# A change to a kernel

A Trainium2 kernel in Tile. Each change is traced through the code before it is run; then its result is given, and at the end why.

## The inputs

From the reference program:

~~~python
D_MODEL = 1024
BATCH = 1
SEQ = 256
DEPTH = 1
D_MIX = D_MODEL
D_POOL = D_MIX // 2
D_ATTN = D_MIX - D_POOL
POOL_WINDOWS = (2, 4, 8, 16)
N_POOL_GROUPS = len(POOL_WINDOWS)
POOL_GROUP_DIM = D_POOL // N_POOL_GROUPS
HEAD_DIM = 64
N_HEADS = D_ATTN // HEAD_DIM
DILATION_PAIRS = ((128, 1), (512, 4), (2048, 16))
Q_BLOCK = 128
D_PROJ_IN = D_POOL + 3 * D_ATTN
D_FF = 2816
N_MOD = 9
EPS = 1e-6
kernel_name = "hybrid_pool_dilated_attn_macaron_block"
_drawn_inputs = setup_inputs
def setup_inputs(seed: int = 0) -> dict:
    key = jax.random.key(seed)
    ks = jax.random.split(key, 20)
    f32 = jnp.float32
    L, D = DEPTH, D_MODEL
    def nrm(k, shape, fan_in, mult=1.0):
        return jax.random.normal(k, shape, f32) * (mult * fan_in ** -0.5)
    def gain(k, shape):
        return 1.0 + 0.05 * jax.random.normal(k, shape, f32)
    return {
        "x": jax.random.normal(ks[0], (BATCH, SEQ, D), f32),
        "c": jax.random.normal(ks[1], (BATCH, D), f32),
        "w_ada": nrm(ks[2], (L, D, N_MOD * D), D, 0.5),
        "b_ada": 0.02 * jax.random.normal(ks[3], (L, N_MOD * D), f32),
        "g_ffn1": gain(ks[4], (L, D)),
        "w1_gate": nrm(ks[5], (L, D, D_FF), D),
        "w1_up": nrm(ks[6], (L, D, D_FF), D),
        "w1_down": nrm(ks[7], (L, D_FF, D), D_FF),
        "g_mix": gain(ks[8], (L, D)),
        "w_in": nrm(ks[9], (L, D, D_PROJ_IN), D),
        "w_pool": nrm(ks[10], (L, N_POOL_GROUPS, POOL_GROUP_DIM, POOL_GROUP_DIM), POOL_GROUP_DIM),
        "pool_scale": gain(ks[11], (L, D_POOL)),
        "w_out": nrm(ks[12], (L, D_MIX, D), D_MIX),
        "g_ffn2": gain(ks[13], (L, D)),
        "w2_gate": nrm(ks[14], (L, D, D_FF), D),
        "w2_up": nrm(ks[15], (L, D, D_FF), D),
        "w2_down": nrm(ks[16], (L, D_FF, D), D_FF),
        "g_final": gain(ks[17], (D,)),
    }
def setup_inputs(seed=0):
    import zlib
    import numpy as np
    out = dict(_drawn_inputs(seed))
    spreads = {}
    factors = {'b_ada': 2.884, 'g_ffn1': 7.643, 'g_mix': 5.079, 'pool_scale': 5.448, 'g_ffn2': 7.552}
    for name, (base, spread) in spreads.items():
        noise = np.random.default_rng([zlib.crc32(name.encode()), seed]).standard_normal(out[name].shape)
        drawn = base * np.exp(spread * noise) if base else spread * noise
        out[name] = jnp.asarray(drawn.astype(out[name].dtype))
    for name, factor in factors.items():
        out[name] = (out[name] * factor).astype(out[name].dtype)
    return out
~~~

## The kernel

This version passes the check below.

~~~python
from contextlib import ExitStack
import numpy as np
import concourse.bass as bass
import concourse.tile as tile
from concourse import mybir
from concourse.bass import ts
from concourse.masks import make_identity
from concourse._compat import with_exitstack
F32 = mybir.dt.float32
F32R = mybir.dt.float32r
AF = mybir.ActivationFunctionType
ALU = mybir.AluOpType
AX = mybir.AxisListType
P = 128
S = 256
NT = S // P
D = 1024
KD = D // P
DFF = 2816
NCH = DFF // 256
NMOD = 9
HEADS = 8
DH = 64
WINDOWS = (2, 4, 8, 16)
EPS = 1e-6
SH1, SC1, GT1, SH2, SC2, GT2, SH3, SC3, GT3 = range(NMOD)
LEAD = 4
HOLD = 4
AHEAD = 5
URGENT = 400
WOUT = (2, 3, 0, 1)
ADA = -100
RAW = 4
PARTS = 11
def plan():
    def pairs(m):
        return [("ada", (m * KD + 2 * i, m * KD + 2 * i + 1)) for i in range(KD // 2)]
    def both(sc, sh):
        return [("ada", (sc * KD + j, sh * KD + j)) for j in range(KD)]
    def ffn(f, first):
        units = []
        for ci in range(first, NCH):
            units += [("gu", (f, ci, 0)), ("gu", (f, ci, 1))]
            if 0 < ci < NCH - HOLD + 1:
                units.append(("down", (f, ci - 1)))
        return units + [("down", (f, ci)) for ci in range(NCH - HOLD, NCH)]
    def weave(main, extra, start, stop):
        out, done = [], 0
        for i, u in enumerate(main):
            out.append(u)
            upto = min(max(i + 1 - start, 0), stop - start) * len(extra) // (stop - start)
            out += extra[done:upto]
            done = max(done, upto)
        return out
    order = []
    lead, third = both(SC1, SH1), both(SC3, SH3)
    for j in range(KD):
        order += [lead[j], ("lead", (0, j))]
    f1 = ffn(0, LEAD)
    f1 = f1[:2] + [("down", (0, ci)) for ci in range(LEAD - 1)] + f1[2:]
    order += weave(f1, pairs(GT1) + both(SC2, SH2) + pairs(GT2), 2, len(f1) - 4)
    mix = [("win", (ci, h)) for ci in (1, 2, 3, 0) for h in range(2)] + [("wout", i) for i in WOUT]
    order += weave(mix, third, 4, 10)
    f2 = ffn(1, 0)
    order += weave(f2, pairs(GT3), 8, len(f2) - 8)
    return order
def pack(inp):
    def f(name):
        return np.asarray(inp[name])
    adaT = f("w_ada")[0].T.reshape(NMOD * KD, P, D)
    gu, down = [], []
    for i in (1, 2):
        g = f(f"w{i}_gate")[0].reshape(KD, P, NCH, 256)
        u = f(f"w{i}_up")[0].reshape(KD, P, NCH, 256)
        gu.append(np.stack([g, u], axis=3))
        down.append(f(f"w{i}_down")[0].reshape(NCH, 2, P, D))
    win = f("w_in")[0].reshape(2, 4, P, 4, 512)
    wout = f("w_out")[0].reshape(4, 2, P, D)
    order = plan()
    w = np.empty((len(order), P, 2048), np.float32)
    for i, (kind, a) in enumerate(order):
        if kind == "ada":
            w[i].reshape(P, 2, D)[:] = adaT[list(a)].transpose(1, 0, 2)
        elif kind == "lead":
            w[i].reshape(P, LEAD, 2, 256)[:] = gu[a[0]][a[1], :, :LEAD]
        elif kind == "gu":
            w[i].reshape(P, 4, 2, 256)[:] = gu[a[0]][4 * a[2]:4 * a[2] + 4, :, a[1]].transpose(1, 0, 2, 3)
        elif kind == "down":
            w[i].reshape(P, 2, D)[:] = down[a[0]][a[1]].transpose(1, 0, 2)
        elif kind == "win":
            w[i].reshape(P, 4, 512)[:] = win[a[1], :, :, a[0]].transpose(1, 0, 2)
        else:
            w[i].reshape(P, 2, D)[:] = wout[a].transpose(1, 0, 2)
    vec = np.concatenate([
        f("b_ada")[0].reshape(NMOD * KD, P).T,
        f("g_ffn1")[0].reshape(KD, P).T,
        f("g_mix")[0].reshape(KD, P).T,
        f("g_ffn2")[0].reshape(KD, P).T,
        f("pool_scale")[0].reshape(4, P).T,
    ], axis=1)
    x = f("x")[0].reshape(NT, P, D).transpose(1, 0, 2).reshape(P, NT * D)
    wpool = f("w_pool")[0].transpose(1, 0, 2).reshape(P, 4 * P)
    return {
        "w": w, "vec": np.ascontiguousarray(vec), "x": np.ascontiguousarray(x),
        "c": np.ascontiguousarray(f("c")), "gf": np.ascontiguousarray(f("g_final")).reshape(1, D),
        "wpool": np.ascontiguousarray(wpool), "band": band(), "bias": bias_table(),
    }
def band():
    t = np.arange(S)
    out = np.zeros((P, 4, 2 * P + 16), np.float32)
    for g, win in enumerate(WINDOWS):
        cnt = np.minimum(t + 1, win).astype(np.float64)
        d = t[None, :] - t[:, None]
        b = np.where((d >= 0) & (d < win), 1.0 / cnt[None, :], 0.0) - (d == 0)
        out[:, g, :P + 16] = b[:P, :P + 16]
        out[:, g, P + 16:] = b[P:, P:]
    return out
def bias_table():
    d = P + np.arange(P)[:, None] - np.arange(S)[None, :]
    cnt = (d <= 128).astype(int) + (d % 4 == 0) + (d % 16 == 0)
    ok = (d >= 0) & (cnt > 0)
    out = np.empty((P, HEADS, S), np.float32)
    for h in range(HEADS):
        slope = 2.0 ** -(8.0 * (h + 1) / HEADS)
        out[:, h] = np.where(ok, slope * d - np.log(np.maximum(cnt, 1)), 1e30)
    return out.reshape(P, HEADS * S)
@with_exitstack
def block_kernel(ctx, tc, w, vec, x, c, gf, wpool, bandd, biasd, out):
    nc = tc.nc
    order = plan()
    const = ctx.enter_context(tc.tile_pool(name="const", bufs=1))
    rawp = ctx.enter_context(tc.tile_pool(name="rawp", bufs=RAW))
    hip = ctx.enter_context(tc.tile_pool(name="hip", bufs=PARTS))
    lop = ctx.enter_context(tc.tile_pool(name="lop", bufs=PARTS))
    npool = ctx.enter_context(tc.tile_pool(name="npool", bufs=3))
    work = ctx.enter_context(tc.tile_pool(name="work", bufs=2))
    dram = ctx.enter_context(tc.tile_pool(name="dram", bufs=1, space=bass.MemoryType.DRAM))
    accp = ctx.enter_context(tc.tile_pool(name="accp", bufs=4, space=bass.MemoryType.PSUM))
    psp = ctx.enter_context(tc.tile_pool(name="psp", bufs=4, space=bass.MemoryType.PSUM))
    mm = nc.tensor.matmul
    urgent = lambda: tc.high_priority(offset=URGENT)
    ffn1_pool = tc.tile_pool(name="ffn1", bufs=1, reuse_waits="tile")
    fp = [ffn1_pool.__enter__()]
    h = const.tile([P, NT * D], F32, name="h")
    crow = work.tile([P, D], F32, name="crow", tag="gt", bufs=1)[0:1, :]
    vecs = const.tile([P, vec.shape[1]], F32, name="vecs")
    nc.sync.dma_start(h[:, 0:D], x[:, 0:D])
    nc.scalar.dma_start(crow, c)
    nc.sync.dma_start(h[:, D:2 * D], x[:, D:2 * D])
    nc.scalar.dma_start(vecs, vec)
    G1, PS = NMOD * KD, NMOD * KD + 3 * KD
    mod = const.tile([P, NMOD * KD], F32, name="mod")
    acol = const.tile([P, 3 * KD], F32, name="acol")
    ident = const.tile([P, P], F32, name="ident")
    make_identity(nc, ident)
    gains = const.tile([P, 3 * KD], F32, name="gains")
    mhalf = const.tile([P, 1], F32, name="mhalf")
    nc.gpsimd.memset(mhalf, -0.5)
    deps = const.tile([P, 1], F32, name="deps")
    nc.gpsimd.memset(deps, D * EPS)
    ones = const.tile([1, P], F32, name="ones")
    nc.vector.memset(ones, 1.0)
    cb = const.tile([P, D], F32, name="cb")
    pos = [0]
    ready = {}
    done_mod = set()
    place = {u: i for i, u in enumerate(order)}
    def fetch():
        i = pos[0]
        pos[0] += 1
        kind, a = order[i]
        raw = rawp.tile([P, 2048], F32, name=f"raw{i}", tag="raw")
        nc.sync.dma_start(raw, w[i])
        if kind == "ada":
            with tc.high_priority(offset=ADA if i >= 2 * KD else 0):
              for s, m in enumerate(a):
                nc.vector.tensor_tensor_reduce(
                    raw[:, ts(s, D)], raw[:, ts(s, D)], cb, 1.0, vecs[:, m:m + 1], ALU.mult, ALU.add, mod[:, m:m + 1])
                done_mod.add(m)
            return
        his, los = [], []
        for s in range(2):
            hi = hip.tile([P, 1024], F32R, name=f"hi{i}_{s}", tag="hi")
            lo = lop.tile([P, 1024], F32R, name=f"lo{i}_{s}", tag="lo")
            n = 1024 // (2 if i == 1 else 1)
            for o in range(0, 1024, n):
                src = raw[:, s * 1024 + o:s * 1024 + o + n]
                nc.scalar.copy(hi[:, o:o + n], src)
                nc.vector.tensor_tensor(lo[:, o:o + n], src, hi[:, o:o + n].bitcast(F32), ALU.subtract)
            his.append(hi)
            los.append(lo)
        ready[(kind, a)] = (his, los)
    def cols(halves, i):
        return halves[i // 2][:, ts(i % 2, 512)]
    def want(kind, a):
        i = place[(kind, a)]
        n = sum(1 for k, _ in order[i + 1:pos[0]] if k != "ada") if pos[0] > i else -1
        while pos[0] < len(order) and n < AHEAD:
            n += order[pos[0]][0] != "ada"
            fetch()
        return ready[(kind, a)]
    def split(hi_ap, lo_ap, src):
        nc.scalar.copy(hi_ap, src)
        nc.vector.tensor_tensor(lo_ap, src, hi_ap.bitcast(F32), ALU.subtract)
    def rstd(t, tag):
        ss = work.tile([P, 2], F32, name=f"ss{tag}", tag="ss")
        for b in range(2):
            sq = work.tile([P, 512], F32, name=f"sq{tag}{b}", tag="t2", bufs=3)
            nc.scalar.activation(sq, h[:, t * D + b * 512:t * D + b * 512 + 512], AF.Square, accum_out=ss[:, b:b + 1])
            if b == 0:
                nc.gpsimd.tensor_tensor(ss[:, 0:1], ss[:, 0:1], deps, ALU.add)
        v = work.tile([P, 1], F32, name=f"v{tag}", tag="v")
        nc.gpsimd.tensor_tensor(v, ss[:, 0:1], ss[:, 1:2], ALU.add)
        r = work.tile([P, 1], F32, name=f"r{tag}", tag="r")
        nc.gpsimd.tensor_tensor(r, v, mhalf, ALU.pow)
        return r
    def turn(src, name):
        pt = psp.tile([P, 4, P], F32, name=name, tag="ps")
        for i in range(4):
            nc.tensor.transpose(pt[:, i, :], src[:, ts(i, P)], ident)
        return pt
    def new_n(tag):
        return (npool.tile([P, KD, P], F32R, name=f"nh{tag}", tag="nh"),
                npool.tile([P, KD, P], F32R, name=f"nl{tag}", tag="nl"))
    def norm_mod(t, which, shm, tag):
        r = rstd(t, tag)
        nh, nl = new_n(tag)
        for b in range(2):
            xs = work.tile([P, 512], F32, name=f"xs{tag}{b}", tag="t2", bufs=3)
            nc.scalar.activation(xs, h[:, t * D + b * 512:t * D + b * 512 + 512], AF.Copy, scale=r)
            pt = turn(xs, f"xt{tag}{b}")
            n32 = work.tile([P, 4, P], F32, name=f"n32{tag}{b}", tag="t2", bufs=3)
            for i in range(4):
                j = 4 * b + i
                a, s = acol[:, which * KD + j:which * KD + j + 1], mod[:, shm * KD + j:shm * KD + j + 1]
                if b == 0:
                    nc.scalar.activation(n32[:, i, :], pt[:, i, :], AF.Identity, bias=s, scale=a)
                else:
                    nc.vector.tensor_scalar(n32[:, i, :], pt[:, i, :], a, s, ALU.mult, ALU.add)
            split(nh[:, 4 * b:4 * b + 4, :], nl[:, 4 * b:4 * b + 4, :], n32)
        return nh, nl
    def scale_cols(which, scm, lo=0, hi=KD):
        assert all(m * KD + j in done_mod for j in range(lo, hi) for m in (scm, scm - 1))
        nc.vector.scalar_tensor_tensor(
            acol[:, which * KD + lo:which * KD + hi], mod[:, scm * KD + lo:scm * KD + hi], 1.0,
            gains[:, which * KD + lo:which * KD + hi], ALU.add, ALU.mult)
    def gate_rows(gtm, factor):
        assert all(gtm * KD + j in done_mod for j in range(KD))
        pt = psp.tile([KD, P], F32, name=f"gp{gtm}", tag="ps")
        nc.tensor.transpose(pt, mod[:, ts(gtm, KD)], ident)
        sb = work.tile([KD, P], F32, name=f"gs{gtm}", tag="gs", bufs=1)
        nc.scalar.activation(sb, pt, AF.Copy, scale=factor)
        d = dram.tile([KD, P], F32, name=f"gd{gtm}", tag=f"gd{gtm}")
        nc.scalar.dma_start(d, sb)
        g = work.tile([P, D], F32, name=f"gt{gtm}", tag="gt", bufs=1)
        nc.scalar.dma_start(g, d.rearrange("(o a) b -> o (a b)", o=1).to_broadcast([P, D]))
        return g
    def residual(t, accs, g, tag):
        for b in range(2):
            tmp = work.tile([P, 512], F32, name=f"res{tag}{t}{b}", tag="t2", bufs=3)
            nc.vector.tensor_tensor(tmp, accs[b], g[:, ts(b, 512)], ALU.mult)
            hs = h[:, t * D + b * 512:t * D + b * 512 + 512]
            nc.vector.tensor_tensor(hs, hs, tmp, ALU.add)
    def gemm(ps, nh, nl, k, whi, wlo, first, last):
        mm(ps, nh[:, k, :], whi, start=first, stop=False)
        mm(ps, nl[:, k, :], whi, start=False, stop=False)
        mm(ps, nh[:, k, :], wlo, start=False, stop=last)
    def ffn_chunk(f, ci, n, t):
        ps = psp.tile([P, 512], F32, name=f"gu{f}_{ci}_{t}", tag="ps")
        for hf in range(2):
            hi, lo = want("gu", (f, ci, hf))
            for k in range(4):
                gemm(ps, n[t][0], n[t][1], 4 * hf + k, cols(hi, k), cols(lo, k),
                     hf == 0 and k == 0, hf == 1 and k == 3)
        return ps
    def swiglu(f, ci, t, ps, pr=None):
        with urgent():
            sg = fp[0].tile([P, 256], F32, name=f"sg{f}_{ci}_{t}", tag="sg", bufs=2)
            nc.scalar.activation(sg, ps[:, 0:256], AF.Silu)
            if pr is None:
                pr = fp[0].tile([P, 256], F32, name=f"pr{f}_{ci}_{t}", tag="pr", bufs=4)
            nc.vector.tensor_tensor(pr, sg, ps[:, 256:512], ALU.mult)
        return pr
    def hidden_t(f, ci, t, pr):
        pt = psp.tile([P, 2, P], F32, name=f"ht{f}_{ci}_{t}", tag="ps")
        for i in range(2):
            nc.tensor.transpose(pt[:, i, :], pr[:, ts(i, P)], ident)
        hh = fp[0].tile([P, 2, P], F32R, name=f"hh{f}_{ci}_{t}", tag="hh", bufs=8)
        hl = fp[0].tile([P, 2, P], F32R, name=f"hl{f}_{ci}_{t}", tag="hl", bufs=8)
        with urgent():
            split(hh, hl, pt)
        return hh, hl
    def down(f, ci, t, hid, accs, banks=(0, 1)):
        hi, lo = want("down", (f, ci))
        hh, hl = hid
        for k in range(2):
            first, last = ci == 0 and k == 0, ci == NCH - 1 and k == 1
            for (a, ww, st, sp) in ((hh, hi, first, False), (hl, hi, False, False), (hh, lo, False, last)):
                for b in banks:
                    mm(accs[b], a[:, k, :], cols(ww, 2 * k + b), start=st, stop=sp)
    def new_acc(tag):
        return [[accp.tile([P, 512], F32, name=f"acc{tag}{t}{b}", tag="acc") for b in range(2)] for t in range(NT)]
    def ffn_rest(f, ci0, n, prev, accs, finish, gate):
        hid = {}
        for ci in range(ci0, NCH):
            ps0 = ffn_chunk(f, ci, n, 0)
            pr0 = swiglu(f, ci, 0, ps0)
            hid[ci - 1] = [hidden_t(f, ci - 1, t, prev[t]) for t in range(NT)]
            ps1 = ffn_chunk(f, ci, n, 1)
            pr1 = swiglu(f, ci, 1, ps1)
            if ci - 1 < NCH - HOLD:
                for t in range(NT):
                    down(f, ci - 1, t, hid[ci - 1][t], accs[t])
            prev = [pr0, pr1]
            if ci == NCH - 2:
                gate()
        last = range(NCH - HOLD, NCH)
        for ci in last[:-1]:
            down(f, ci, 0, hid[ci][0], accs[0])
        hid[NCH - 1] = [hidden_t(f, NCH - 1, t, prev[t]) for t in range(NT)]
        down(f, NCH - 1, 0, hid[NCH - 1][0], accs[0])
        finish(0)
        for banks in ((0, 1),) if f == 0 else ((0,), (1,)):
            for ci in last:
                down(f, ci, 1, hid[ci][1], accs[1], banks)
    for b in range(2):
        pc = psp.tile([P, 512], F32, name=f"pc{b}", tag="ps")
        mm(pc, ones, crow[:, ts(b, 512)], start=True, stop=True)
        nc.scalar.activation(cb[:, ts(b, 512)], pc, AF.Silu)
    xT = [fp[0].tile([P, 4, S], F32, name=f"xT{b}", tag="prl", bufs=2) for b in range(2)]
    xs, rs = [], []
    for t in range(NT):
        xs.append(hip.tile([P, D], F32, name=f"xs{t}", tag="hi"))
        v = work.tile([P, 1], F32, name=f"vx{t}", tag="v")
        ht = h[:, ts(t, D)]
        nc.vector.tensor_tensor_reduce(xs[t], ht, ht, 1.0, D * EPS, ALU.mult, ALU.add, v)
        rs.append(work.tile([P, 1], F32, name=f"rx{t}", tag="r"))
        nc.gpsimd.tensor_tensor(rs[t], v, mhalf, ALU.pow)
    for t in range(NT):
        nc.vector.tensor_scalar(xs[t], h[:, ts(t, D)], rs[t], None, ALU.mult)
        for b in range(2):
            pt = turn(xs[t][:, ts(b, 512)], f"xt{t}{b}")
            nc.scalar.copy(xT[b][:, :, ts(t, P)], pt)
    nc.vector.tensor_scalar(gains, vecs[:, G1:PS], float(D) ** 0.5, None, ALU.mult)
    n1 = [new_n(f"a{t}") for t in range(NT)]
    lead = [[(psp if t else accp).tile([P, 512], F32, name=f"ld{t}{ci}", tag="ps" if t else "acc")
             for t in range(NT)] for ci in range(LEAD)]
    for j in range(KD):
        hi, lo = want("lead", (0, j))
        with urgent():
            scale_cols(0, SC1, j, j + 1)
            n32 = work.tile([P, S], F32, name=f"n32a{j}", tag="t2", bufs=3)
            nc.scalar.activation(n32, xT[j // 4][:, j % 4, :], AF.Identity, bias=mod[:, SH1 * KD + j:SH1 * KD + j + 1],
                                 scale=acol[:, j:j + 1])
            for t in range(NT):
                nh, nl = n1[t]
                split(nh[:, j, :], nl[:, j, :], n32[:, ts(t, P)])
        passes = ((0, hi), (1, hi), (0, lo))
        items = [(ci, t) for ci in range(LEAD) for t in range(NT)]
        if j < KD - 1:
            steps = [(p, it) for p in range(3) for it in items]
        else:
            steps = [(p, it) for it in items for p in range(3)]
        for p, (ci, t) in steps:
            a, ww = passes[p]
            mm(lead[ci][t], n1[t][a][:, j, :], cols(ww, ci), start=j == 0 and p == 0, stop=j == KD - 1 and p == 2)
    prl = [fp[0].tile([P, 4, 256], F32, name=f"prl{b}", tag="prl", bufs=2) for b in range(2)]
    prs = [[swiglu(0, ci, t, lead[ci][t], prl[ci // 2][:, 2 * (ci % 2) + t, :]) for t in range(NT)]
           for ci in range(LEAD)]
    nm = {}
    def finish1(t):
        with urgent():
            if t == 0:
                scale_cols(1, SC2)
            residual(t, acc[t], nm["g"], "a")
            nm[t] = norm_mod(t, 1, SH2, f"b{t}")
    ps40 = ffn_chunk(0, LEAD, n1, 0)
    pr40 = swiglu(0, LEAD, 0, ps40)
    hids = [[hidden_t(0, ci, t, prs[ci][t]) for t in range(NT)] for ci in range(2)]
    ps41 = ffn_chunk(0, LEAD, n1, 1)
    pr41 = swiglu(0, LEAD, 1, ps41)
    acc = new_acc("f0")
    for ci in range(LEAD):
        if ci > 1:
            hids.append([hidden_t(0, ci, t, prs[ci][t]) for t in range(NT)])
        for t in range(NT):
            down(0, ci, t, hids[ci][t], acc[t])
    ffn_rest(0, LEAD + 1, n1, [pr40, pr41], acc, finish1, lambda: nm.update(g=gate_rows(GT1, 0.5)))
    ffn1_pool.__exit__(None, None, None)
    mix_pool = tc.tile_pool(name="mix", bufs=1, reuse_waits="tile")
    xp = mix_pool.__enter__()
    def zchunk(ci, t, scale=1.0):
        ps = accp.tile([P, 512], F32, name=f"zp{ci}{t}", tag="acc")
        for hf in range(2):
            hi, lo = want("win", (ci, hf))
            for k in range(4):
                gemm(ps, nm[t][0], nm[t][1], 4 * hf + k, cols(hi, k), cols(lo, k),
                     hf == 0 and k == 0, hf == 1 and k == 3)
        z = xp.tile([P, 512], F32, name=f"z{ci}{t}", tag="z", bufs=4)
        with urgent():
            nc.scalar.activation(z, ps, AF.Copy, scale=scale)
        return z
    def heads_t(z, dst, t, tag):
        pt = turn(z, f"qt{tag}{t}")
        nc.scalar.copy(dst[:, :, ts(t, P)], pt)
    qT = xp.tile([P, 4, S], F32, name="qT")
    kT = xp.tile([P, 4, S], F32, name="kT")
    probs = {}
    def scores(hd):
        hp, o = hd // 2, (hd % 2) * DH
        ps = psp.tile([P, 384], F32, name=f"sc{hd}", tag="ps")
        mm(ps[:, 0:P], qT[o:o + DH, hp, 0:P], kT[o:o + DH, hp, 0:P], start=True, stop=True)
        mm(ps[:, P:3 * P], qT[o:o + DH, hp, P:S], kT[o:o + DH, hp, :], start=True, stop=True)
        if hd % 2 == 0:
            scores.bias = xp.tile([P, 2 * S], F32, name=f"bias{hd}", tag="bias", bufs=4)
            nc.scalar.dma_start(scores.bias, biasd[:, hd * S:hd * S + 2 * S])
        bias = scores.bias[:, ts(hd % 2, S)]
        p = xp.tile([P, 384], F32, name=f"p{hd}", tag="p", bufs=3)
        mx = work.tile([P, 2], F32, name=f"mx{hd}", tag="mx", bufs=4)
        den = work.tile([P, 2], F32, name=f"den{hd}", tag="den", bufs=4)
        rec = work.tile([P, 2], F32, name=f"rec{hd}", tag="rec", bufs=4)
        for t, sl in ((0, slice(0, P)), (1, slice(P, 3 * P))):
            nc.vector.tensor_tensor_reduce(p[:, sl], ps[:, sl], bias[:, P:S] if t == 0 else bias, 1.0, 3e38,
                                           ALU.add, ALU.min, mx[:, t:t + 1])
            nc.scalar.activation(p[:, sl], p[:, sl], AF.Exp, bias=mx[:, t:t + 1], scale=-1.0,
                                 accum_out=den[:, t:t + 1])
        nc.vector.reciprocal(rec, den)
        for t, sl in ((0, slice(0, P)), (1, slice(P, 3 * P))):
            nc.vector.tensor_scalar(p[:, sl], p[:, sl], rec[:, t:t + 1], None, ALU.mult)
        probs[hd] = p
    def heads_out(hp, v, y):
        pts = []
        for hd in (2 * hp, 2 * hp + 1):
            pt = psp.tile([P, 3, P], F32, name=f"pt{hd}", tag="ps")
            for i in range(3):
                nc.tensor.transpose(pt[:, i, :], probs[hd][:, ts(i, P)], ident)
            sb = xp.tile([P, 384], F32, name=f"pts{hd}", tag="pts", bufs=2)
            nc.scalar.copy(sb, pt.rearrange("p a b -> p (a b)"))
            pts.append(sb)
        ps = psp.tile([P, S], F32, name=f"yt{hp}", tag="ps")
        for e in range(2):
            hd = 2 * hp + e
            o = slice(e * DH, e * DH + DH)
            mm(ps[o, :], v[0][:, ts(hd, DH)], pts[e][:, 0:S], start=True, stop=False)
            mm(ps[o, P:S], v[1][:, ts(hd, DH)], pts[e][:, S:384], start=False, stop=True)
        for t in range(NT):
            split(y[t][0][:, 4 + hp, :], y[t][1][:, 4 + hp, :], ps[:, ts(t, P)])
    def pool_group(g, u, y):
        bands = xp.tile([P, 2 * P + 16], F32, name=f"bands{g}", tag="bands", bufs=4)
        nc.scalar.dma_start(bands, bandd[:, g])
        wp = xp.tile([P, P], F32, name=f"wp{g}", tag="wp", bufs=4)
        nc.scalar.dma_start(wp, wpool[:, ts(g, P)])
        ps = psp.tile([P, S], F32, name=f"po{g}", tag="ps")
        mm(ps[:, 0:P], u[0][:, ts(g, P)], bands[:, 0:P], start=True, stop=True)
        mm(ps[:, P:S], u[1][:, ts(g, P)], bands[:, P + 16:], start=True, stop=False)
        mm(ps[:, P:P + 16], u[0][:, ts(g, P)], bands[:, P:P + 16], start=False, stop=True)
        pl = xp.tile([P, S], F32, name=f"pl{g}", tag="pl", bufs=1)
        nc.scalar.copy(pl, ps)
        p2 = psp.tile([P, S], F32, name=f"pw{g}", tag="ps")
        mm(p2, wp, pl, start=True, stop=True)
        sc = vecs[:, PS + g:PS + g + 1]
        for t in range(NT):
            yh, yl = y[t]
            nc.scalar.activation(yh[:, g, :], p2[:, ts(t, P)], AF.Copy, scale=sc)
            nc.vector.scalar_tensor_tensor(yl[:, g, :], p2[:, ts(t, P)], sc, yh[:, g, :].bitcast(F32),
                                           ALU.mult, ALU.subtract)
    q0 = zchunk(1, 0, -DH ** -0.5)
    k0 = zchunk(2, 0)
    finish1(1)
    with urgent():
        heads_t(q0, qT, 0, "q")
        heads_t(k0, kT, 0, "k")
    q1 = zchunk(1, 1, -DH ** -0.5)
    k1 = zchunk(2, 1)
    v0 = zchunk(3, 0)
    with urgent():
        heads_t(q1, qT, 1, "q")
        heads_t(k1, kT, 1, "k")
        for hd in range(4):
            scores(hd)
    v1 = zchunk(3, 1)
    y = [new_n(f"y{t}") for t in range(NT)]
    v = (v0, v1)
    u0 = zchunk(0, 0)
    with urgent():
        heads_out(0, v, y)
        for hd in range(4, 6):
            scores(hd)
        heads_out(1, v, y)
        for hd in range(6, 8):
            scores(hd)
    u1 = zchunk(0, 1)
    with urgent():
        for g in range(4):
            pool_group(g, (u0, u1), y)
    heads_out(2, v, y)
    heads_out(3, v, y)
    acc2 = new_acc("m")
    def wout(t, banks):
        for n, i in enumerate(WOUT):
            hi, lo = want("wout", i)
            yh, yl = y[t]
            for kk in range(2):
                k = 2 * i + kk
                for (a, ww, st, sp) in ((yh, hi, n + kk == 0, False), (yl, hi, False, False),
                                        (yh, lo, False, n == 3 and kk == 1)):
                    for b in banks:
                        mm(acc2[t][b], a[:, k, :], cols(ww, 2 * kk + b), start=st, stop=sp)
    n3 = {}
    def finish2(t):
        with urgent():
            if t == 0:
                scale_cols(2, SC3)
            residual(t, acc2[t], nm["g2"], "m")
            n3[t] = norm_mod(t, 2, SH3, f"c{t}")
    nm["g2"] = gate_rows(GT2, 1.0)
    wout(0, (0, 1))
    finish2(0)
    wout(1, (0, 1))
    mix_pool.__exit__(None, None, None)
    ffn2_pool = tc.tile_pool(name="ffn2", bufs=1, reuse_waits="tile")
    fp[0] = ffn2_pool.__enter__()
    ps00 = ffn_chunk(1, 0, n3, 0)
    pr00 = swiglu(1, 0, 0, ps00)
    ps10 = ffn_chunk(1, 1, n3, 0)
    pr10 = swiglu(1, 1, 0, ps10)
    finish2(1)
    ps01 = ffn_chunk(1, 0, n3, 1)
    pr01 = swiglu(1, 0, 1, ps01)
    acc3 = new_acc("f1")
    hid = [hidden_t(1, 0, 0, pr00)]
    ps11 = ffn_chunk(1, 1, n3, 1)
    pr11 = swiglu(1, 1, 1, ps11)
    hid.append(hidden_t(1, 0, 1, pr01))
    for t in range(NT):
        down(1, 0, t, hid[t], acc3[t])
    gfb = fp[0].tile([P, D], F32, name="gfb")
    nc.scalar.dma_start(gfb, gf.to_broadcast([P, D]))
    nc.scalar.mul(gfb, gfb, float(D) ** 0.5)
    def finish3(t):
        with urgent():
            residual(t, acc3[t], nm["g3"], "f")
            r = rstd(t, f"o{t}")
            o = fp[0].tile([P, D], F32, name=f"o{t}", tag="o", bufs=2)
            for b in range(2):
                sl = ts(b, 512)
                nc.vector.tensor_tensor(o[:, sl], h[:, t * D + b * 512:t * D + b * 512 + 512], gfb[:, sl], ALU.mult)
            nc.vector.tensor_scalar(o[:, 0:512], o[:, 0:512], r, None, ALU.mult)
            nc.sync.dma_start(out[t * P:(t + 1) * P, 0:512], o[:, 0:512])
            nc.scalar.activation(o[:, 512:D], o[:, 512:D], AF.Copy, scale=r)
            nc.scalar.dma_start(out[t * P:(t + 1) * P, 512:D], o[:, 512:D])
    ffn_rest(1, 2, n3, [pr10, pr11], acc3, finish3, lambda: nm.update(g3=gate_rows(GT3, 0.5)))
    finish3(1)
    ffn2_pool.__exit__(None, None, None)
_INS = ["w", "vec", "x", "c", "gf", "wpool", "band", "bias"]
_OUTS = [((S, D), "float32")]
def kernel(**inputs):
    import concourse.bacc as _bacc
    from concourse.bass_utils import run_bass_kernel_spmd as _run
    packed = pack(inputs)
    nc = _bacc.Bacc("TRN2", target_bir_lowering=False, num_devices=1)
    arrays, args = {}, []
    for name in _INS:
        a = np.ascontiguousarray(packed[name])
        arrays[f"in_{name}_dram"] = a
        args.append(nc.dram_tensor(f"in_{name}_dram", a.shape, mybir.dt.from_np(a.dtype), kind="ExternalInput").ap())
    for i, (shape, dtype) in enumerate(_OUTS):
        dt = mybir.dt.from_np(np.dtype(dtype))
        args.append(nc.dram_tensor(f"out_{i}_dram", shape, dt, kind="ExternalOutput").ap())
    with tile.TileContext(nc) as tc:
        block_kernel(tc, *args)
    r = _run(nc, [arrays], core_ids=[0])
    return np.asarray(r.results[0]["out_0_dram"]).reshape(1, S, D)
~~~

## The check

Each version is built for the chip and then run in the instruction-level simulator with its race detector on. The run must end, and the outputs must be finite and agree with the reference within bounds. A version can fail by a data race, a semaphore race, a deadlock, NaN or inf, wrong values, a read of memory that it has not written, or a refusal by the build. The simulator fills memory that was never written with NaN and refuses most reads of bytes that still belong to an earlier tile. Tile gives a tile its slot at its first write; tiles of one tag take their slots in the order in which the code first writes them, while other ready work may be reordered; a deadlock over slots is found when the kernel is built. The race detector takes semaphore waits and drains, with what follows from them, as order. Queue order serves between TensorE's matmuls and transposes, except in the row-tile case below; on another engine it does not order a compute instruction's write after an earlier compute instruction's read, whatever the distance. It also counts as data races, when nothing orders them, two engines on one PSUM bank and 32-partition quadrant, reads included; two matmuls from different row tiles of one tiling mode into one bank and quadrant; and two Pool instructions in which different Q7 cores both read or both write the same 16 partitions, the cores being counted from each operand's start partition. A wait on an engine's compute instruction covers its earlier compute instructions. Most reads of SBUF or PSUM bytes last written under another tensor's name are refused, padding included.

## Change 1, to the kernel above

~~~diff
--- before.py
+++ after.py
@@ -28,7 +28,9 @@
 HOLD = 4
 AHEAD = 5
 URGENT = 400
-WOUT = (2, 3, 0, 1)
+TURN = 2
+T2 = 3
+WOUT = (2, 0, 1, 3)
 ADA = -100
 RAW = 4
 PARTS = 11
@@ -205,7 +207,7 @@
     def rstd(t, tag):
         ss = work.tile([P, 2], F32, name=f"ss{tag}", tag="ss")
         for b in range(2):
-            sq = work.tile([P, 512], F32, name=f"sq{tag}{b}", tag="t2", bufs=3)
+            sq = work.tile([P, 512], F32, name=f"sq{tag}{b}", tag="t2", bufs=T2)
             nc.scalar.activation(sq, h[:, t * D + b * 512:t * D + b * 512 + 512], AF.Square, accum_out=ss[:, b:b + 1])
             if b == 0:
                 nc.gpsimd.tensor_tensor(ss[:, 0:1], ss[:, 0:1], deps, ALU.add)
@@ -222,22 +224,27 @@
     def new_n(tag):
         return (npool.tile([P, KD, P], F32R, name=f"nh{tag}", tag="nh"),
                 npool.tile([P, KD, P], F32R, name=f"nl{tag}", tag="nl"))
-    def norm_mod(t, which, shm, tag):
+    def norm_rows(t, tag):
         r = rstd(t, tag)
+        xs = []
+        for b in range(2):
+            xs.append(work.tile([P, 512], F32, name=f"xs{tag}{b}", tag="t2", bufs=T2))
+            nc.scalar.activation(xs[b], h[:, t * D + b * 512:t * D + b * 512 + 512], AF.Copy, scale=r)
+        return xs
+    def norm_mod(xs, which, shm, tag):
         nh, nl = new_n(tag)
         for b in range(2):
-            xs = work.tile([P, 512], F32, name=f"xs{tag}{b}", tag="t2", bufs=3)
-            nc.scalar.activation(xs, h[:, t * D + b * 512:t * D + b * 512 + 512], AF.Copy, scale=r)
-            pt = turn(xs, f"xt{tag}{b}")
-            n32 = work.tile([P, 4, P], F32, name=f"n32{tag}{b}", tag="t2", bufs=3)
-            for i in range(4):
-                j = 4 * b + i
-                a, s = acol[:, which * KD + j:which * KD + j + 1], mod[:, shm * KD + j:shm * KD + j + 1]
-                if b == 0:
-                    nc.scalar.activation(n32[:, i, :], pt[:, i, :], AF.Identity, bias=s, scale=a)
-                else:
-                    nc.vector.tensor_scalar(n32[:, i, :], pt[:, i, :], a, s, ALU.mult, ALU.add)
-            split(nh[:, 4 * b:4 * b + 4, :], nl[:, 4 * b:4 * b + 4, :], n32)
+            pt = turn(xs[b], f"xt{tag}{b}")
+            with urgent():
+                n32 = work.tile([P, 4, P], F32, name=f"n32{tag}{b}", tag="t2", bufs=T2)
+                for i in range(4):
+                    j = 4 * b + i
+                    a, s = acol[:, which * KD + j:which * KD + j + 1], mod[:, shm * KD + j:shm * KD + j + 1]
+                    if b == 0:
+                        nc.scalar.activation(n32[:, i, :], pt[:, i, :], AF.Identity, bias=s, scale=a)
+                    else:
+                        nc.vector.tensor_scalar(n32[:, i, :], pt[:, i, :], a, s, ALU.mult, ALU.add)
+                split(nh[:, 4 * b:4 * b + 4, :], nl[:, 4 * b:4 * b + 4, :], n32)
         return nh, nl
     def scale_cols(which, scm, lo=0, hi=KD):
         assert all(m * KD + j in done_mod for j in range(lo, hi) for m in (scm, scm - 1))
@@ -257,7 +264,7 @@
         return g
     def residual(t, accs, g, tag):
         for b in range(2):
-            tmp = work.tile([P, 512], F32, name=f"res{tag}{t}{b}", tag="t2", bufs=3)
+            tmp = work.tile([P, 512], F32, name=f"res{tag}{t}{b}", tag="t2", bufs=T2)
             nc.vector.tensor_tensor(tmp, accs[b], g[:, ts(b, 512)], ALU.mult)
             hs = h[:, t * D + b * 512:t * D + b * 512 + 512]
             nc.vector.tensor_tensor(hs, hs, tmp, ALU.add)
@@ -265,11 +272,13 @@
         mm(ps, nh[:, k, :], whi, start=first, stop=False)
         mm(ps, nl[:, k, :], whi, start=False, stop=False)
         mm(ps, nh[:, k, :], wlo, start=False, stop=last)
-    def ffn_chunk(f, ci, n, t):
+    def ffn_chunk(f, ci, n, t, between={}):
         ps = psp.tile([P, 512], F32, name=f"gu{f}_{ci}_{t}", tag="ps")
         for hf in range(2):
             hi, lo = want("gu", (f, ci, hf))
             for k in range(4):
+                if 4 * hf + k in between:
+                    between[4 * hf + k]()
                 gemm(ps, n[t][0], n[t][1], 4 * hf + k, cols(hi, k), cols(lo, k),
                      hf == 0 and k == 0, hf == 1 and k == 3)
         return ps
@@ -319,9 +328,11 @@
             down(f, ci, 0, hid[ci][0], accs[0])
         hid[NCH - 1] = [hidden_t(f, NCH - 1, t, prev[t]) for t in range(NT)]
         down(f, NCH - 1, 0, hid[NCH - 1][0], accs[0])
-        finish(0)
+        after = finish(0)
         for banks in ((0, 1),) if f == 0 else ((0,), (1,)):
             for ci in last:
+                if after and ci == last[TURN]:
+                    after()
                 down(f, ci, 1, hid[ci][1], accs[1], banks)
     for b in range(2):
         pc = psp.tile([P, 512], F32, name=f"pc{b}", tag="ps")
@@ -349,7 +360,7 @@
         hi, lo = want("lead", (0, j))
         with urgent():
             scale_cols(0, SC1, j, j + 1)
-            n32 = work.tile([P, S], F32, name=f"n32a{j}", tag="t2", bufs=3)
+            n32 = work.tile([P, S], F32, name=f"n32a{j}", tag="t2", bufs=T2)
             nc.scalar.activation(n32, xT[j // 4][:, j % 4, :], AF.Identity, bias=mod[:, SH1 * KD + j:SH1 * KD + j + 1],
                                  scale=acol[:, j:j + 1])
             for t in range(NT):
@@ -373,7 +384,8 @@
             if t == 0:
                 scale_cols(1, SC2)
             residual(t, acc[t], nm["g"], "a")
-            nm[t] = norm_mod(t, 1, SH2, f"b{t}")
+            xs = norm_rows(t, f"b{t}")
+        return lambda: nm.update({t: norm_mod(xs, 1, SH2, f"b{t}")})
     ps40 = ffn_chunk(0, LEAD, n1, 0)
     pr40 = swiglu(0, LEAD, 0, ps40)
     hids = [[hidden_t(0, ci, t, prs[ci][t]) for t in range(NT)] for ci in range(2)]
@@ -389,20 +401,19 @@
     ffn1_pool.__exit__(None, None, None)
     mix_pool = tc.tile_pool(name="mix", bufs=1, reuse_waits="tile")
     xp = mix_pool.__enter__()
-    def zchunk(ci, t, scale=1.0):
+    def zchunk(ci, t, scale=1.0, between={}):
         ps = accp.tile([P, 512], F32, name=f"zp{ci}{t}", tag="acc")
         for hf in range(2):
             hi, lo = want("win", (ci, hf))
             for k in range(4):
+                if 4 * hf + k in between:
+                    between[4 * hf + k]()
                 gemm(ps, nm[t][0], nm[t][1], 4 * hf + k, cols(hi, k), cols(lo, k),
                      hf == 0 and k == 0, hf == 1 and k == 3)
         z = xp.tile([P, 512], F32, name=f"z{ci}{t}", tag="z", bufs=4)
         with urgent():
             nc.scalar.activation(z, ps, AF.Copy, scale=scale)
         return z
-    def heads_t(z, dst, t, tag):
-        pt = turn(z, f"qt{tag}{t}")
-        nc.scalar.copy(dst[:, :, ts(t, P)], pt)
     qT = xp.tile([P, 4, S], F32, name="qT")
     kT = xp.tile([P, 4, S], F32, name="kT")
     probs = {}
@@ -411,22 +422,23 @@
         ps = psp.tile([P, 384], F32, name=f"sc{hd}", tag="ps")
         mm(ps[:, 0:P], qT[o:o + DH, hp, 0:P], kT[o:o + DH, hp, 0:P], start=True, stop=True)
         mm(ps[:, P:3 * P], qT[o:o + DH, hp, P:S], kT[o:o + DH, hp, :], start=True, stop=True)
-        if hd % 2 == 0:
-            scores.bias = xp.tile([P, 2 * S], F32, name=f"bias{hd}", tag="bias", bufs=4)
-            nc.scalar.dma_start(scores.bias, biasd[:, hd * S:hd * S + 2 * S])
-        bias = scores.bias[:, ts(hd % 2, S)]
-        p = xp.tile([P, 384], F32, name=f"p{hd}", tag="p", bufs=3)
-        mx = work.tile([P, 2], F32, name=f"mx{hd}", tag="mx", bufs=4)
-        den = work.tile([P, 2], F32, name=f"den{hd}", tag="den", bufs=4)
-        rec = work.tile([P, 2], F32, name=f"rec{hd}", tag="rec", bufs=4)
-        for t, sl in ((0, slice(0, P)), (1, slice(P, 3 * P))):
-            nc.vector.tensor_tensor_reduce(p[:, sl], ps[:, sl], bias[:, P:S] if t == 0 else bias, 1.0, 3e38,
-                                           ALU.add, ALU.min, mx[:, t:t + 1])
-            nc.scalar.activation(p[:, sl], p[:, sl], AF.Exp, bias=mx[:, t:t + 1], scale=-1.0,
-                                 accum_out=den[:, t:t + 1])
-        nc.vector.reciprocal(rec, den)
-        for t, sl in ((0, slice(0, P)), (1, slice(P, 3 * P))):
-            nc.vector.tensor_scalar(p[:, sl], p[:, sl], rec[:, t:t + 1], None, ALU.mult)
+        with urgent():
+            if hd % 2 == 0:
+                scores.bias = xp.tile([P, 2 * S], F32, name=f"bias{hd}", tag="bias", bufs=4)
+                nc.scalar.dma_start(scores.bias, biasd[:, hd * S:hd * S + 2 * S])
+            bias = scores.bias[:, ts(hd % 2, S)]
+            p = xp.tile([P, 384], F32, name=f"p{hd}", tag="p", bufs=3)
+            mx = work.tile([P, 2], F32, name=f"mx{hd}", tag="mx", bufs=4)
+            den = work.tile([P, 2], F32, name=f"den{hd}", tag="den", bufs=4)
+            rec = work.tile([P, 2], F32, name=f"rec{hd}", tag="rec", bufs=4)
+            for t, sl in ((0, slice(0, P)), (1, slice(P, 3 * P))):
+                nc.vector.tensor_tensor_reduce(p[:, sl], ps[:, sl], bias[:, P:S] if t == 0 else bias, 1.0, 3e38,
+                                               ALU.add, ALU.min, mx[:, t:t + 1])
+                nc.scalar.activation(p[:, sl], p[:, sl], AF.Exp, bias=mx[:, t:t + 1], scale=-1.0,
+                                     accum_out=den[:, t:t + 1])
+            nc.vector.reciprocal(rec, den)
+            for t, sl in ((0, slice(0, P)), (1, slice(P, 3 * P))):
+                nc.vector.tensor_scalar(p[:, sl], p[:, sl], rec[:, t:t + 1], None, ALU.mult)
         probs[hd] = p
     def heads_out(hp, v, y):
         pts = []
@@ -435,7 +447,8 @@
             for i in range(3):
                 nc.tensor.transpose(pt[:, i, :], probs[hd][:, ts(i, P)], ident)
             sb = xp.tile([P, 384], F32, name=f"pts{hd}", tag="pts", bufs=2)
-            nc.scalar.copy(sb, pt.rearrange("p a b -> p (a b)"))
+            with urgent():
+                nc.scalar.copy(sb, pt.rearrange("p a b -> p (a b)"))
             pts.append(sb)
         ps = psp.tile([P, S], F32, name=f"yt{hp}", tag="ps")
         for e in range(2):
@@ -443,8 +456,9 @@
             o = slice(e * DH, e * DH + DH)
             mm(ps[o, :], v[0][:, ts(hd, DH)], pts[e][:, 0:S], start=True, stop=False)
             mm(ps[o, P:S], v[1][:, ts(hd, DH)], pts[e][:, S:384], start=False, stop=True)
-        for t in range(NT):
-            split(y[t][0][:, 4 + hp, :], y[t][1][:, 4 + hp, :], ps[:, ts(t, P)])
+        with urgent():
+            for t in range(NT):
+                split(y[t][0][:, 4 + hp, :], y[t][1][:, 4 + hp, :], ps[:, ts(t, P)])
     def pool_group(g, u, y):
         bands = xp.tile([P, 2 * P + 16], F32, name=f"bands{g}", tag="bands", bufs=4)
         nc.scalar.dma_start(bands, bandd[:, g])
@@ -455,49 +469,46 @@
         mm(ps[:, P:S], u[1][:, ts(g, P)], bands[:, P + 16:], start=True, stop=False)
         mm(ps[:, P:P + 16], u[0][:, ts(g, P)], bands[:, P:P + 16], start=False, stop=True)
         pl = xp.tile([P, S], F32, name=f"pl{g}", tag="pl", bufs=1)
-        nc.scalar.copy(pl, ps)
+        with urgent():
+            nc.scalar.copy(pl, ps)
         p2 = psp.tile([P, S], F32, name=f"pw{g}", tag="ps")
         mm(p2, wp, pl, start=True, stop=True)
-        sc = vecs[:, PS + g:PS + g + 1]
-        for t in range(NT):
-            yh, yl = y[t]
-            nc.scalar.activation(yh[:, g, :], p2[:, ts(t, P)], AF.Copy, scale=sc)
-            nc.vector.scalar_tensor_tensor(yl[:, g, :], p2[:, ts(t, P)], sc, yh[:, g, :].bitcast(F32),
-                                           ALU.mult, ALU.subtract)
-    q0 = zchunk(1, 0, -DH ** -0.5)
-    k0 = zchunk(2, 0)
-    finish1(1)
-    with urgent():
-        heads_t(q0, qT, 0, "q")
-        heads_t(k0, kT, 0, "k")
-    q1 = zchunk(1, 1, -DH ** -0.5)
-    k1 = zchunk(2, 1)
-    v0 = zchunk(3, 0)
-    with urgent():
-        heads_t(q1, qT, 1, "q")
-        heads_t(k1, kT, 1, "k")
-        for hd in range(4):
-            scores(hd)
-    v1 = zchunk(3, 1)
+        with urgent():
+            sc = vecs[:, PS + g:PS + g + 1]
+            for t in range(NT):
+                yh, yl = y[t]
+                nc.scalar.activation(yh[:, g, :], p2[:, ts(t, P)], AF.Copy, scale=sc)
+                nc.vector.scalar_tensor_tensor(yl[:, g, :], p2[:, ts(t, P)], sc, yh[:, g, :].bitcast(F32),
+                                               ALU.mult, ALU.subtract)
+    after = finish1(1)
+    QS = -DH ** -0.5
     y = [new_n(f"y{t}") for t in range(NT)]
-    v = (v0, v1)
-    u0 = zchunk(0, 0)
-    with urgent():
-        heads_out(0, v, y)
-        for hd in range(4, 6):
-            scores(hd)
-        heads_out(1, v, y)
-        for hd in range(6, 8):
-            scores(hd)
-    u1 = zchunk(0, 1)
-    with urgent():
-        for g in range(4):
-            pool_group(g, (u0, u1), y)
-    heads_out(2, v, y)
-    heads_out(3, v, y)
+    z = {}
+    def turn_heads(name, dst, t):
+        def go():
+            pt = turn(z[name], f"t{name}")
+            with urgent():
+                nc.scalar.copy(dst[:, :, ts(t, P)], pt)
+        return go
+    z["q0"] = zchunk(1, 0, QS)
+    z["k0"] = zchunk(2, 0, 1.0, {1: after, 3: turn_heads("q0", qT, 0)})
+    z["q1"] = zchunk(1, 1, QS, {3: turn_heads("k0", kT, 0)})
+    z["k1"] = zchunk(2, 1, 1.0, {3: turn_heads("q1", qT, 1)})
+    sc = [lambda hd=hd: scores(hd) for hd in range(HEADS)]
+    ho = [lambda hp=hp: heads_out(hp, (z["v0"], z["v1"]), y) for hp in range(HEADS // 2)]
+    z["v0"] = zchunk(3, 0, 1.0, {3: turn_heads("k1", kT, 1), 5: sc[0], 7: sc[1]})
+    z["v1"] = zchunk(3, 1, 1.0, {1: sc[2]})
+    z["u0"] = zchunk(0, 0, 1.0, {1: ho[0], 2: sc[3], 3: sc[4], 7: ho[1]})
+    sc[5]()
+    z["u1"] = zchunk(0, 1, 1.0, {0: sc[6], 4: ho[2], 5: sc[7]})
+    for g in range(4):
+        pool_group(g, (z["u0"], z["u1"]), y)
+    ho[3]()
     acc2 = new_acc("m")
-    def wout(t, banks):
+    def wout(t, banks, after=None):
         for n, i in enumerate(WOUT):
+            if after and n == TURN:
+                after()
             hi, lo = want("wout", i)
             yh, yl = y[t]
             for kk in range(2):
@@ -512,19 +523,20 @@
             if t == 0:
                 scale_cols(2, SC3)
             residual(t, acc2[t], nm["g2"], "m")
-            n3[t] = norm_mod(t, 2, SH3, f"c{t}")
+            xs = norm_rows(t, f"c{t}")
+        return lambda: n3.update({t: norm_mod(xs, 2, SH3, f"c{t}")})
     nm["g2"] = gate_rows(GT2, 1.0)
     wout(0, (0, 1))
-    finish2(0)
-    wout(1, (0, 1))
+    after = finish2(0)
+    wout(1, (0, 1), after)
     mix_pool.__exit__(None, None, None)
     ffn2_pool = tc.tile_pool(name="ffn2", bufs=1, reuse_waits="tile")
     fp[0] = ffn2_pool.__enter__()
+    after = finish2(1)
     ps00 = ffn_chunk(1, 0, n3, 0)
     pr00 = swiglu(1, 0, 0, ps00)
-    ps10 = ffn_chunk(1, 1, n3, 0)
+    ps10 = ffn_chunk(1, 1, n3, 0, {1: after})
     pr10 = swiglu(1, 1, 0, ps10)
-    finish2(1)
     ps01 = ffn_chunk(1, 0, n3, 1)
     pr01 = swiglu(1, 0, 1, ps01)
     acc3 = new_acc("f1")
~~~

### Trace

1. The diff in order, no judgement.
   - Constants: `TURN = 2`, `T2 = 3`, `WOUT` from (2, 3, 0, 1) to (2, 0, 1, 3). This touches `plan()`, `pack()` and `wout`.
   - `rstd`, `residual` and the lead loop: `bufs=3` becomes `bufs=T2` on tag "t2".
   - `norm_mod` splits into `norm_rows` (rstd and two `xs` tiles) and a later `norm_mod` (turn, `n32`, split). Tags: t2, ps, nh, nl.
   - `ffn_chunk` and `zchunk` take `between`, called before gemm number 4*hf+k.
   - `ffn_rest` calls `after()` at `last[TURN]`. `finish1` and `finish2` return lambdas.
   - `heads_t` is replaced by `turn_heads`. `urgent()` moves inside `scores`, `heads_out` and `pool_group`.
   - The mixer is rewritten with interleaved callbacks. Tags: z, p, bias, pts, ps, acc, nh, nl.
   - `wout` gains `after`, and `finish2(1)` moves ahead of the first FFN2 chunk.

2. `T2` equals the old 3, so no space changes. Can `xs` tiles held across other work starve t2? `norm_rows` leaves two tiles live. The next t2 tile in code is n32 of b=0, which takes the third slot. Its readers (`split`) finish, and `xs[0]` ends with its transposes, so n32 of b=1 has a slot. Between the lists and their lambdas lie only `down`, `ffn_chunk`, `zchunk`, `swiglu` and `wout`, none of which uses t2. `residual(1)` of `finish1` comes after lambda b0, and that of `finish2` after lambda c0. No cycle appears.

3. `WOUT`: `plan()` emits units 2, 0, 1, 3, `pack` fills by that same order, and `wout` asks by `want("wout", i)`. With k = 2*i+kk the k values are 4, 5, 0, 1, 2, 3, 6, 7, so every block of `y` is read once. `start` is set at n+kk == 0 and `stop` at n == 3, kk == 1. `wout(1)` rereads the four units: 8 of 11 hi slots, as it must. No unit is skipped.

4. `ffn_rest`: `last = range(7, 11)`, so `last[2]` is 9. For f = 0 the banks loop runs once, so the lambda runs once, before `down(0, 9, 1)`. For f = 1 `finish3` returns None and the guard skips it. `nm[0]` is therefore set before `zchunk(1, 0)`. `scale_cols(1, SC2)` ran in `finish1(0)`, and its assert also covers SH2, so both operands of n32 have writers.

5. Are names bound when the callbacks run? `after` (b1) runs at gemm 1 of k0, which reads `nm[0]`; `nm[1]` is first read by q1. `turn_heads("q0")` runs in k0, "k0" in q1, "q1" in k1 and "k1" at gemm 3 of v0. `sc[0]` follows at gemm 5, when qT and kT are wholly written. `ho[0]` runs in u0, after `z["v0"]` and `z["v1"]` are assigned. Inside `zchunk` the name `z` is a local tile, but `turn_heads` closes over the outer dict. `sc` binds hd by default argument. `n3[1]` is set at gemm 1 of `ffn_chunk(1, 1, n3, 0)`, before `ffn_chunk(1, 0, n3, 1)`. Bound in each case.

6. Tag p, 3 slots: sc0, sc1, sc2 fill them. `ho[0]` reads p0 and p1; sc3 and sc4 take those. `ho[1]` reads p2 and p3; sc5 and sc6 follow. `ho[2]` reads p4 and p5, then sc7. At most three are live. `scores` is still called in order 0 to 7, so `scores.bias` of an odd head is its even neighbour's tile; four bias slots serve four tiles.

7. Tag z, 4 slots: q0, k0, q1, k1, then v0, v1, u0, u1. v0's evacuation needs q0 free (turned in k0); v1 needs k0, u0 needs q1. u1 needs k1, turned in v0. The last four live together and fit. Tag acc: each zchunk takes one bank and its `activation` frees it; `finish1(1)` now reads acc[1] even before q0. acc2's four tiles find all z banks evacuated.

8. Tags nh and nl, 3 slots. FFN1 holds a0, a1; b0 takes the third. b1 takes one a slot and y0 the other. y1 is first written in `ho[0]`, inside u0 at gemm 1, while b0 is still needed by gemms 1 to 7 and b1 by u1. Is this a cycle? y1's write needs b0's release, hence u0's gemm 7. Does gemm 7 need anything behind y1's write? It needs b0, the weights of win (0, 1) and its acc bank, which has been its own since gemm 0. Weights need hi/lo slots, freed by chunks 1 to 3. None depends on y1.

9. The same wait holds yt0 in a ps bank. Tag ps then has three banks for sc3, sc4, pt2, pt3 and yt1. sc3 and sc4 free theirs by `tensor_tensor_reduce`, pt2 and pt3 by the copies to `pts`. yt1 is then held as well, leaving two free. `ho[1]`'s transposes need p2 and p3, whose exp on ScalarE does not depend on y1. That exp stands after the y1 split in code on a FIFO engine, so is a queue cycle possible? A tile gets its slot at first write, and ready work may pass a write whose slot is not free. The y1 split is not ready; the exp is. ScalarE's order thus places the exp first, and y1's split follows gemm 7. With that order a slot cycle does not close.

10. Later: c0 is written in `wout(1)` at n = 2 with y1 occupying one slot; y0, b0 and b1 have ended, so two are free. c1 follows. Norm tiles come from outer pools, so closing `mix` or `ffn1` before a lambda runs touches nothing of theirs. gt has one slot: `gate_rows(GT2)` comes after both `finish1` residuals, and GT3 after both `finish2`.

11. PSUM. Heads use row tiles at 0 or 64, yet each `scores` call writes its own bank from one row tile. A reused bank first waits for its VectorE or ScalarE reader. Interleaved gemms write an acc or another ps bank; the Trainium skill's PSUM page says `first_mm` clears only the output's bank, so an open z group keeps its bits. In `heads_out` the two heads write different quadrants, and each add follows its start matmul.

12. `urgent()` changes only priority; data edges remain. Pool instructions remain those of `rstd`, all starting at partition 0. `ho[3]` after the pool groups fills k = 7 of `y` before any `wout` read.

13. Forecast: no certain fault was met. The riskiest new access is y1's first write inside u0, with three nh slots taken. It is closed by u0's remaining gemms reading only b0, weights and an already owned acc bank, so b0 can be released and the split can follow. A deadlock stays the main residual chance.

Verdict before the run: it passes the check (chance of passing: 84 in 100).

### Result

The version passed the check.

## Why change 1 passed

A near version deadlocked:

~~~text
DeadlockException: Deadlock detected!
Tile p3_2166 (needed by I-2170, InstCustomDveAnt from kernel.py::435) is waiting for a slot of tag 'p' of pool 'mix' (bufs=3); all of that tag's slots are held by p0_2101, p1_2121, p2_2146.
Tile pt0_2260 (needed by I-2261, InstMatmult from kernel.py::448) is waiting for a slot of tag 'ps' of pool 'psp' (bufs=4); all of that tag's slots are held by sc3_2163, sc4_2183, sc5_2205, sc6_2238.
[cut]
~~~

From that version to this one:

~~~diff
--- before.py
+++ after.py
@@ -31,5 +31,5 @@
 TURN = 2
 T2 = 3
-WOUT = (2, 3, 0, 1)
+WOUT = (2, 0, 1, 3)
 ADA = -100
 RAW = 4
@@ -495,12 +495,14 @@
     z["q1"] = zchunk(1, 1, QS, {3: turn_heads("k0", kT, 0)})
     z["k1"] = zchunk(2, 1, 1.0, {3: turn_heads("q1", qT, 1)})
-    z["v0"] = zchunk(3, 0, 1.0, {3: turn_heads("k1", kT, 1), 5: lambda: scores(0), 7: lambda: scores(1)})
-    z["v1"] = zchunk(3, 1, 1.0, {1: lambda: scores(2), 3: lambda: scores(3), 5: lambda: scores(4), 7: lambda: scores(5)})
-    v = (z["v0"], z["v1"])
-    z["u0"] = zchunk(0, 0, 1.0, {1: lambda: scores(6), 3: lambda: heads_out(0, v, y), 5: lambda: scores(7)})
-    z["u1"] = zchunk(0, 1, 1.0, {1: lambda: heads_out(1, v, y), 4: lambda: heads_out(2, v, y)})
-    heads_out(3, v, y)
+    sc = [lambda hd=hd: scores(hd) for hd in range(HEADS)]
+    ho = [lambda hp=hp: heads_out(hp, (z["v0"], z["v1"]), y) for hp in range(HEADS // 2)]
+    z["v0"] = zchunk(3, 0, 1.0, {3: turn_heads("k1", kT, 1), 5: sc[0], 7: sc[1]})
+    z["v1"] = zchunk(3, 1, 1.0, {1: sc[2]})
+    z["u0"] = zchunk(0, 0, 1.0, {1: ho[0], 2: sc[3], 3: sc[4], 7: ho[1]})
+    sc[5]()
+    z["u1"] = zchunk(0, 1, 1.0, {0: sc[6], 4: ho[2], 5: sc[7]})
     for g in range(4):
         pool_group(g, (z["u0"], z["u1"]), y)
+    ho[3]()
     acc2 = new_acc("m")
     def wout(t, banks, after=None):
~~~

The easiest place to break is the head order across tags `p` (bufs=3) and `ps` (bufs=4). `scores` writes a `ps` bank that only its `tensor_tensor_reduce` into `p` reads, and a `p` slot is freed only by the transposes in `heads_out`, which need a `ps` bank too.

The near version traced `scores(0)` to `scores(6)` before `heads_out(0)`. Its message shows p0, p1, p2 in all `p` slots and p3 waiting. sc3, sc4, sc5, sc6 then hold all four banks, unread, and pt0 waits for one. pt0 would free p0, so the cycle closes.

Here `z["v1"] = zchunk(3, 1, 1.0, {1: sc[2]})` stops at three score tiles, and `{1: ho[0], 2: sc[3], 3: sc[4], 7: ho[1]}` puts pt0 ahead of sc3. Then `sc[5]()` and `0: sc[6]` follow `ho[1]`, and `5: sc[7]` follows `ho[2]`. Each score tile finds a `p` slot that earlier code frees, so no bank stays stalled.

The deciding rule comes from the stated Tile behaviour, with the slots and holders confirmed by the message: a slot is taken at first write, in code order within a tag. The version before the change had four scores before `heads_out(0)`, so ahead of that call only sc3 could stall and three banks remained.

On a chip. No chip run of this version is shown, and a pass in the simulator leaves that open.

The trace in hindsight. The forecast was right. Step 6 decided it by pairing each score with the `ho` call that frees its `p` slot; step 9 did the same for the banks. Step 13 ranked y1's first write as riskiest; the near run shows the `p` and `ps` cycle as a real one. Its doubt about deadlock is settled at build, and so is the y1 wait of step 8.

Step 9 is false for p2: "That exp stands after the y1 split in code". p2's exp comes from `sc[2]` in v1, before `ho[0]`; only p3's stands after.

Step 12 is false: "Pool instructions remain those of `rstd`". The prologue also issues two `nc.gpsimd.memset` calls and the `pow` into `rs[t]`.

To carry over. When calls that fill a small tag are moved ahead of the calls that drain it, count how many producers beyond that tag's slots are traced before the first drain. Check that the PSUM banks they hold leave one for the drain itself.
